# A change to a kernel

A Trainium2 kernel in raw Bass. Each change is traced through the code before it is run; then its result is given, and at the end why.

## The inputs

From the reference program:

~~~python
D_MODEL = 1024
BATCH = 1
SEQ = 1024
DEPTH = 1
HEAD_DIM = 64
N_SB_HEADS = 8
N_FOX_HEADS = 8
D_SB = N_SB_HEADS * HEAD_DIM
D_FOX = N_FOX_HEADS * HEAD_DIM
D_MIX = D_SB + D_FOX
D_IN = 3 * D_SB + 3 * D_FOX + D_MIX + N_FOX_HEADS
Q_BLOCK = 128
EPS = 1e-6
kernel_name = "hybrid_stickbreaking_fox_adaln"
_drawn_inputs = setup_inputs
def setup_inputs(seed: int = 0) -> dict:
    key = jax.random.key(seed)
    ks = jax.random.split(key, 12)
    x = jax.random.normal(ks[0], (BATCH, SEQ, D_MODEL), jnp.float32)
    c = jax.random.normal(ks[1], (BATCH, D_MODEL), jnp.float32)
    w_ada = jax.random.normal(ks[2], (DEPTH, D_MODEL, 3 * D_MODEL), jnp.float32) * (0.1 * D_MODEL ** -0.5)
    b_ada = jax.random.normal(ks[3], (DEPTH, 3 * D_MODEL), jnp.float32) * 0.02
    g_norm = 1.0 + 0.02 * jax.random.normal(ks[4], (DEPTH, D_MODEL), jnp.float32)
    w_in = jax.random.normal(ks[5], (DEPTH, D_MODEL, D_IN), jnp.float32) * (D_MODEL ** -0.5)
    b_f = (jnp.linspace(1.0, 6.0, N_FOX_HEADS, dtype=jnp.float32)[None, :]
           + 0.1 * jax.random.normal(ks[6], (DEPTH, N_FOX_HEADS), jnp.float32))
    g_grp = 1.0 + 0.02 * jax.random.normal(ks[7], (DEPTH, D_MIX), jnp.float32)
    w_out = jax.random.normal(ks[8], (DEPTH, D_MIX, D_MODEL), jnp.float32) * (D_MIX ** -0.5)
    g_final = 1.0 + 0.02 * jax.random.normal(ks[9], (D_MODEL,), jnp.float32)
    return {"x": x, "c": c, "w_ada": w_ada, "b_ada": b_ada, "g_norm": g_norm,
            "w_in": w_in, "b_f": b_f, "g_grp": g_grp, "w_out": w_out, "g_final": g_final}
def setup_inputs(seed=0):
    import zlib
    import numpy as np
    out = dict(_drawn_inputs(seed))
    spreads = {}
    factors = {'g_norm': 3.303, 'g_grp': 5.587, 'g_final': 2.848}
    for name, (base, spread) in spreads.items():
        noise = np.random.default_rng([zlib.crc32(name.encode()), seed]).standard_normal(out[name].shape)
        drawn = base * np.exp(spread * noise) if base else spread * noise
        out[name] = __import__('jax').numpy.asarray(drawn.astype(out[name].dtype))
    for name, factor in factors.items():
        out[name] = (out[name] * factor).astype(out[name].dtype)
    return out
~~~

## The kernel

This version passes the check below. Parts that the changes do not touch are left out, as marked.

~~~python
from contextlib import ExitStack
import numpy as np
import concourse.bass as bass
from concourse import mybir
def hybrid_trunk_kernel(nc, x, x_t, c, c_cols, w_ada_t, w_ada_first, const_cols, w_blocks, w_f, w_out, g_final, identity, out):
    fp32 = mybir.dt.float32
    fp32r = mybir.dt.float32r
    bf16 = mybir.dt.bfloat16
    ALU = mybir.AluOpType
    ACT = mybir.ActivationFunctionType
    P = 128
    SEQ, D = x.shape
    HD = 64
    DC = D // P
    TB = SEQ // P
    HALF = 512
    NHALF = SEQ // HALF
    N_TYPE = 512
    PAIRS = 2 * N_TYPE // P
    STEPS = 2 * TB
    UNITS = PAIRS * STEPS
    GROUPS = UNITS // 2
    EPS = 1e-6
    MASKED = -1e30
    SCALE = HD ** -0.5
    LOWEST = -3e38
    def is_sb(g):
        return (g // STEPS) % 2 == 0
    def unit(g):
        return g // STEPS, (g % STEPS) // TB, g % TB
    def pieces(g):
        n = (g % TB + 1) * P
        return [(a, min(a + HALF, n)) for a in range(0, n, HALF)]
    def tgroups(g):
        n = g % TB + 1
        return [(a, min(a + 4, n)) for a in range(0, n, 4)]
    def numbered(events):
        return {e: i + 1 for i, e in enumerate(events)}
    blocks = [(0, "q"), (0, "k"), (0, "v"), (-1, "f")]
    for p in range(PAIRS):
        if p + 1 < PAIRS:
            blocks += [(p + 1, "q"), (p + 1, "v"), (p + 1, "k"), (p, "g")]
        else:
            blocks += [(p, "g")]
    N_FIRST = 4
    FIRST_LO = (0, 3, 1, 2)
    PE_COLUMNS = 2
    DVE_ROWS = 3
    F_LO = 32
    F_LATER = 64
    units = [(0, "q", 0), (0, "k", 0), (0, "v", 0), (0, "v", 1), (-1, "f", 0), (-1, "f", 1), (0, "k", 1), (0, "q", 1)]
    units += [(p, kind, h) for p, kind in blocks[N_FIRST:] for h in range(NHALF)]
    block_no = {b: i for i, b in enumerate(blocks)}
    unit_no = {u: i for i, u in enumerate(units)}
    k_units = [i for i, u in enumerate(units) if u[1] == "k"]
    def w_block(p, kind):
        t, j = p % 2, p // 2
        group = 6 + t if kind == "g" else 3 * t + "qkv".index(kind)
        return w_blocks[group * (N_TYPE // P) + j]
    first_pieces = [(th, d) for th in range(NHALF) for d in range(DC)]
    all_units = list(range(UNITS))
    S_PIECE = numbered([(g, j) for g in all_units for j in range(len(pieces(g)))])
    SB_PIECE = numbered([(g, j) for g in all_units if is_sb(g) for j in range(len(pieces(g)))])
    FX_PIECE = numbered([(g, j) for g in all_units if not is_sb(g) for j in range(len(pieces(g)))])
    SB_UNIT = numbered([g for g in all_units if is_sb(g)])
    FX_UNIT = numbered([g for g in all_units if not is_sb(g)])
    piece_list = list(S_PIECE)
    SUMS_AT = 3
    def squares_added(p):
        return max(0, p - 1)
    FORGET_PARTS, FORGET_LOGS, FORGET_SCAN = (2, 4), 7, 10
    LO_BEHIND = (1, 5, 8, 13)
    K_SECOND, K_WHOLE = 10, 11
    V_NEXT, V_FIRST = (9, 10), 2
    t_items = []
    for g in all_units + [UNITS]:
        p, i = g // STEPS, g % STEPS
        if i in V_NEXT and p + 1 < PAIRS:
            t_items.append(("V", p + 1, V_NEXT.index(i)))
        if g == V_FIRST:
            t_items.append(("V", 0, 1))
        if g < UNITS and (p, i) == (PAIRS - 1, SUMS_AT):
            t_items.append(("SS", p - 1, 0))
        if g < UNITS and (p, i) == (PAIRS - 1, SUMS_AT + 1):
            t_items.append(("SS", p - 2, 0))
        if g == UNITS:
            t_items.append(("SS", p - 1, 0))
        if g < UNITS:
            t_items += [("T", g, j) for j in range(len(tgroups(g)))]
        if g == 0:
            t_items.append(("V", 0, 0))
    T_ITEM = numbered(t_items)
    T_HI = numbered([e for e in t_items if e[0] != "SS"])
    LO_UNITS = numbered([u for u in units if u[1] != "v"])
    LAST = PAIRS - 1
    Y_SPLIT = numbered([LAST - 1, LAST])
    jobs = [("w", h, m) for h in range(NHALF) for m in range(DC)]
    jobs += [("y", h, m) for m in range(LAST - 2) for h in range(NHALF)]
    job_steps = [(p, i) for p in (1, 3) for i in (1, 2, 5, 6, 8, 9, 10, 12)]
    job_steps += [(LAST - 2, i) for i in (1, 2, 4, 5, 6, 8, 9, 10, 11, 12)]
    JOB_AT = dict(zip(job_steps, range(len(jobs))))
    JOBS_BY = {p: sum(q <= p for q, _ in job_steps) for p in range(-1, PAIRS)}
    QUARTERS = 4
    QUARTER_AT = {(LAST - 1, 3 + 3 * k): k for k in range(QUARTERS)}
    STORED = 3
    sb_tiles = [(t + TB - STORED) % TB for t in range(TB)]
    sb_units = [(sb_tiles[t], h) for t, h in ((0, 0), (1, 0), (0, 1), (1, 1))]
    sb_units += [(t, h) for t in sb_tiles[2:] for h in range(2)]
    SB_FROM = 4
    SB_COUNTS = (1, 1, 1, 1, 2, 2, 2, 2, 1, 1, 1, 1)
    SB_AT = {i: range(sum(SB_COUNTS[:i - SB_FROM]), sum(SB_COUNTS[:i - SB_FROM + 1])) for i in range(SB_FROM, STEPS)}
    SB_NO = numbered(sb_units)
    X_AT = {1: (0,), 2: (1,), 3: (2, 3), 6: (4,)}
    x_tiles = x.rearrange("(t p) d -> t p d", p=P)
    out_tiles = out.rearrange("(t p) d -> t p d", p=P)
    ada_tiles = w_ada_t.rearrange("(n p) k -> n p k", p=P)
    wo_tiles = w_out.rearrange("(m p) n -> m p n", p=P)
    ctx = ExitStack()
    with ctx:
        def sb(name, shape, dt=fp32):
            return ctx.enter_context(nc.sbuf_tensor(name, shape, dt))
        def sem(name):
            return ctx.enter_context(nc.semaphore(name))
        y_dram = nc.dram_tensor("y_scratch", (PAIRS, P, SEQ), fp32, kind="Internal").ap()
        y_split_dram = nc.dram_tensor("y_split_scratch", (PAIRS, P, 2, SEQ), fp32, kind="Internal").ap()
        w_split_dram = nc.dram_tensor("w_split_scratch", (NHALF, 2, P, DC, HALF), fp32, kind="Internal").ap()
        c_dram = nc.dram_tensor("forget_scratch", (8, SEQ), fp32, kind="Internal").ap()
        sb_dram = nc.dram_tensor("sb_out_scratch", (TB, P, D), fp32, kind="Internal").ap()
        gate_dram = nc.dram_tensor("gate_scratch", (1, D), fp32, kind="Internal").ap()
# ... lines 130 to 148 left out
        stacks, (w_early, ada_early, x_row6, _, x_row7) = sb_with_early(
            "stacks", [P, 2, 2, 3, SEQ], [[P, 2, DC, P], [P, 3, SEQ], [P, SEQ], [P, 4, SEQ], [P, SEQ]])
        v_stack, (x_late,) = sb_with_early("v_stack", [P, 2, 2, TB, P], [[P, DC, HALF]])
        pt_hi, (squares_junk, root_diag, roots) = sb_with_early("pt_hi", [P, TB, 2 * P],
                                                                [[P, SEQ], [P, HALF], [P, HALF]])
# ... lines 154 to 157 left out
        U = [work[:, 0, :], work[:, 1, :]]
        R = [work[:, 2, :], work[:, 3, :]]
        CUM = [work[:, 4, :], work[:, 5, :]]
        VT = work[:, 6, :]
        O_T = work[:, 7, :]
        G_T = work[:, 8, :]
        sq_sum = sb("sq_sum", [P, 2, SEQ])
        spare = sb("spare", [P, 2, HALF])
        gate_half = spare[:, 0, :]
        o_shift = spare[:, 1, :].rearrange("p (s n) -> p s n", s=2)
        ident = sb("ident", [P, P])
        ident_r = sb("ident_r", [P, P], fp32r)
        ident_bf = sb("ident_bf", [P, P], bf16)
        mask_f = sb("mask_f", [P, 2, P])
        mask_bf = sb("mask_bf", [P, 2, P], bf16)
        ones_square = sb("ones", [P, P])
        ones = ones_square[:, 0:1]
        small = sb("small", [P, 200])
        c_parts = sb("c_parts", [P, 3, DC])
        ada = small[:, 0:24]
        b_ada_sb = small[:, 24:48]
        g_norm_sb = small[:, 48:56]
        g_grp_sb = small[:, 56:64]
        a_cols = small[:, 176:184]
        root_first = small[:, 184:185]
        ss_x = small[:, 72:80]
        shift = small[:, 192:200]
        rms_v = small[:, 80:96]
        rms_s = small[:, 96:112]
        rms_y = small[:, 112:128]
        rms_t = small[:, 128:144]
        ss_o = small[:, 144:160]
        b_f_sb = small[0:8, 64:65]
        row_max = small[:, 164:168]
        neg_max = small[:, 168:170]
        row_sum = small[:, 170:172]
        row_inv = small[:, 172:174]
        bf_neg = small[0:8, 174:175]
        ss_last = small[:, 175:176]
        psum = ctx.enter_context(nc.psum_tensor("psum", [P, 8, 512], fp32))
        PROJ = [psum[:, i, :] for i in range(8)]
        SCORE = [psum[:, 2, :], psum[:, 3, :], psum[:, 4, :]]
        TRANS = [psum[:, 5, :], psum[:, 6, :]]
        OUT = psum[:, 7, :]
        s_const = sem("s_const")
        s_x = [sem(f"s_x{i}") for i in range(TB)]
        s_ssx = sem("s_ssx")
        s_ssd = sem("s_ssd")
        s_ccol = sem("s_ccol")
        s_ccsig = sem("s_ccsig")
        s_ccact = sem("s_ccact")
        s_adap = sem("s_adap")
        s_xt = sem("s_xt")
        s_diag = sem("s_diag")
        s_rdown = sem("s_rdown")
        s_rall = sem("s_rall")
        s_xscaled = sem("s_xscaled")
        s_xchunk = [sem(f"s_xchunk{i}") for i in range(4)]
        s_xna = sem("s_xna")
        s_xnd = sem("s_xnd")
        s_hfull = sem("s_hfull")
        s_wa = [sem(f"s_wa{i}") for i in range(9)]
        s_c = sem("s_c")
        s_call = sem("s_call")
        s_csig = sem("s_csig")
        s_cact = sem("s_cact")
        s_ada = sem("s_ada")
        s_b1 = sem("s_b1")
        s_acol = sem("s_acol")
        s_rv = sem("s_rv")
        s_rs = sem("s_rs")
        s_rn = sem("s_rn")
        s_hhi = sem("s_hhi")
        s_hlo = sem("s_hlo")
        s_mask = sem("s_mask")
        s_maskb = sem("s_maskb")
        s_ones = sem("s_ones")
        s_wraw = sem("s_wraw")
        s_wearly = [sem(f"s_wearly{i}") for i in range(3)]
        s_fzero = sem("s_fzero")
        s_fhi = sem("s_fhi")
        s_whi = sem("s_whi")
        s_wlo = sem("s_wlo")
        s_wlof = sem("s_wlof")
        s_proj = sem("s_proj")
        s_phk = sem("s_phk")
        s_phi = sem("s_phi")
        s_plo = sem("s_plo")
        s_f = sem("s_f")
        s_fa = sem("s_fa")
        s_cum = sem("s_cum")
        s_cumb = sem("s_cumb")
        s_score = sem("s_score")
        s_sig = sem("s_sig")
        s_scan = sem("s_scan")
        s_logit = sem("s_logit")
        s_max = sem("s_max")
        s_exp = sem("s_exp")
        s_inv = sem("s_inv")
        s_prob = sem("s_prob")
        s_t = sem("s_t")
        s_thi = sem("s_thi")
        s_tfree = sem("s_tfree")
        s_pv = sem("s_pv")
        s_pvs = sem("s_pvs")
        s_pvd = sem("s_pvd")
        s_y = sem("s_y")
        s_sqa = sem("s_sqa")
        s_sq = sem("s_sq")
        s_yst = sem("s_yst")
        s_yhi = sem("s_yhi")
        s_ylo = sem("s_ylo")
        s_grow = sem("s_grow")
        s_jld = [sem(f"s_jld{i}") for i in range(2)]
        s_jsc = sem("s_jsc")
        s_jhi = sem("s_jhi")
        s_jlo = sem("s_jlo")
        s_qld = sem("s_qld")
        s_qhi = sem("s_qhi")
        s_qlo = sem("s_qlo")
        s_qst = sem("s_qst")
        s_jst = [sem(f"s_jst{i}") for i in range(2)]
        s_ypl = [sem(f"s_ypl{i}") for i in range(PAIRS - 2)]
        s_wol = [sem(f"s_wol{i}") for i in range(4)]
        s_zst = [sem(f"s_zst{i}") for i in range(STORED)]
        s_zld = [sem(f"s_zld{i}") for i in range(STORED)]
        s_wg = [sem(f"s_wg{i}") for i in range(4)]
        s_id = sem("s_id")
        s_gate = sem("s_gate")
        s_gst = sem("s_gst")
        s_row = sem("s_row")
        s_op = sem("s_op")
        s_opb = sem("s_opb")
        s_osb = sem("s_osb")
        s_oph = sem("s_oph")
        s_finh = sem("s_finh")
        s_fin = sem("s_fin")
        s_fsq = sem("s_fsq")
        s_done = sem("s_done")
        s_xr = [sem(f"s_xr{i}") for i in range(TB)]
        s_store = [sem(f"s_store{i}") for i in range(TB)]
        block = ctx.enter_context(nc.Block())
        def proj_bank(u):
            return (2, 3, 4, 0, 6, 6, 1, 7)[u] if u < 2 * N_FIRST else u % 2
        X_BANK = TRANS[0]
        X_PARTS = [slice(0, 2 * P), slice(2 * P, 4 * P), slice(4 * P, D)]
        def x_row(t):
            return (work[:, t, :] if t < 4 else (x_rows_late[:, 0, :], x_rows_late[:, 1, :], x_row6[:], x_row7[:])[t - 4])
        ROOT_BANK = 1
        def raw_of(b):
            return (w_raw[:], w_early[:, 0], w_early[:, 1], w_f_raw[:])[b] if b < N_FIRST else w_raw[:]
        def w_parts(b):
            if b in (2, 3, 4):
                flat = stacks[:, 1, :, :, :].rearrange("p h s (c n) -> p (h s) c n", n=P)
                return flat[:, 2 * (b - 2)], flat[:, 2 * (b - 2) + 1]
            return w_hi[:, b % 2], w_lo[:, b % 2]
        def ada_column_of(n):
            return n // 2 + DC * (n % 2) if n < 2 * DC else n
        def y_parts(m):
            kind, j = m % 2, m // 2
            if kind == 0 and j < 3:
                flat = stacks[:, 0, :, :, :].rearrange("p h s n -> p (h s) n")
                return flat[:, 2 * j + 1, :], flat[:, 2 * j, :]
            if kind == 0:
                flat = v_stack[:, 0, :, :, :].rearrange("p h b n -> p h (b n)")
                return flat[:, 0, :], flat[:, 1, :]
            if j < 2:
                return tuple(w[:, j].rearrange("p c n -> p (c n)") for w in (w_hi, w_lo))
            return stacks[:, 1, j - 2, 1, :], stacks[:, 1, j - 2, 0, :]
        w_flat = w_raw[:].rearrange("p c n -> p (c n)")
        GATE_LAST = w_flat
        Z = [G_T, R[0], R[1], VT, CUM[0], G_T, R[0], R[1]]
        RES = Z[STORED:] + [U[1], O_T, U[0]]
        SQUARES = U[0]
        def gate_of(p):
            return GATE_LAST if p == LAST else G_T
        ADA_SLOTS = [VT, O_T, G_T, ada_early[:, 0, :], ada_early[:, 1, :], ada_early[:, 2, :], CUM[1]]
        LATE_SLOTS = 2
        GATE_FROM = 1
        def ada_slot(n):
            return n % 7 if n < 2 * DC else 7 + n % LATE_SLOTS
        def ada_stage(n):
            if n < 2 * DC:
                return ADA_SLOTS[ada_slot(n)]
            slot = n % LATE_SLOTS
            return x_late[:, DC - 4 + 2 * slot:DC - 2 + 2 * slot, :].rearrange("p a n -> p (a n)")
        ADA_BANK = psum[:, 7, 0:PE_COLUMNS]
        def wait_column(engine, n):
            if n < PE_COLUMNS:
                engine.wait_ge(s_adap, n + 1)
            else:
                engine.wait_ge(s_ada, n + 1 - PE_COLUMNS)
        def ada_loads(n):
            return sum(ada_slot(m) == ada_slot(n) for m in range(n + 1))
        def ada_slot_before(n):
            return max((m for m in range(n) if ada_slot(m) == ada_slot(n)), default=None)
        @block.sync
        def _(sp):
            sp.dma_start(CUM[0][0:1, :], c[0:1, :]).then_inc(s_c, 16)
            def load_w(b):
                sp.wait_ge(s_wlo, 1 if b == N_FIRST else b)
                sp.dma_start(w_raw[:], w_block(*blocks[b])).then_inc(s_wraw, 16)
            def load_ada(n):
                if n == 6:
                    sp.wait_ge(s_cact, 1)
                before = ada_slot_before(n)
                if before is not None:
                    wait_column(sp, before)
                if n >= 2 * DC:
                    sp.wait_ge(s_xscaled, DC)
                src = (w_ada_first[n].rearrange("p c n -> p (c n)") if n < PE_COLUMNS
                       else ada_tiles[ada_column_of(n)])
                sp.dma_start(ada_stage(n), src).then_inc(s_wa[ada_slot(n)], 16)
            def load_x(t):
                sp.dma_start(x_row(t), x_tiles[t]).then_inc(s_x[t], 16)
            def load_x_chunks(j):
                sp.dma_start(x_late[:, 2 * j:2 * j + 2, :],
                             x_t[2 * j:2 * j + 2].rearrange("c p n -> p c n")).then_inc(s_xchunk[j], 16)
            for n in range(PE_COLUMNS):
                load_ada(n)
            for t in range(4):
                load_x(t)
            sp.dma_start(w_raw[:], w_block(0, "q")).then_inc(s_wraw, 16)
            sp.dma_start(w_early[:, 0], w_block(0, "k")).then_inc(s_wearly[0], 16)
            for n in range(PE_COLUMNS, 4):
                load_ada(n)
            sp.dma_start(w_early[:, 1], w_block(0, "v")).then_inc(s_wearly[1], 16)
            for n in range(4, 2 * DC):
                load_ada(n)
                if n in (5, 7, 9, 11):
                    load_x(n // 2 + 2)
            for j in range(4):
                load_x_chunks(j)
            load_w(N_FIRST)
            for n in range(2 * DC, 2 * DC + LATE_SLOTS):
                load_ada(n)
            def store_gate():
                sp.wait_ge(s_gate, 1)
                sp.dma_start(gate_dram.rearrange("a (b p) -> p (a b)", p=P), a_cols,
                             allow_slow_non_contiguous=True).then_inc(s_gst, 16)
            def load_job(n):
                kind, half, m = jobs[n]
                cols = slice(half * HALF, (half + 1) * HALF)
                slot = n % 2
                if (n - 1) // DC != n // DC and kind == "w":
                    sp.wait_ge(s_gst, 16)
# ... lines 404 to 409 left out
                if n >= 2:
                    sp.wait_ge(s_jst[slot], 16 * (n // 2))
                if kind == "y":
                    sp.wait_ge(s_yst, 16 * (m + 1))
                src = wo_tiles[m] if kind == "w" else y_dram[m]
                sp.dma_start(R[slot][:, 0:HALF], src[:, cols]).then_inc(s_jld[slot], 16)
            def store_job(n):
                kind, half, m = jobs[n]
                slot = n % 2
                sp.wait_ge(s_jlo, n + 1)
                dst = (w_split_dram[half, :, :, m, :].rearrange("s p n -> p s n") if kind == "w"
                       else y_split_dram[m, :, :, half * HALF:(half + 1) * HALF])
                sp.dma_start(dst, R[slot].rearrange("p (s n) -> p s n", s=2)).then_inc(s_jst[slot], 16)
            def quarter(k):
                width = SEQ // QUARTERS
                if k >= 1:
                    sp.wait_ge(s_qlo, k)
                    sp.dma_start(y_split_dram[LAST - 2, :, :, (k - 1) * width:k * width],
                                 gate_half.rearrange("p (s n) -> p s n", s=2)).then_inc(s_qst, 16)
                if k < QUARTERS:
                    if k == 0:
                        sp.wait_ge(s_jlo, 2 * DC)
                        sp.wait_ge(s_yst, 16 * (LAST - 1))
                    else:
                        sp.wait_ge(s_qst, 16 * k)
                    sp.dma_start(gate_half[:, 0:width],
                                 y_dram[LAST - 2, :, k * width:(k + 1) * width]).then_inc(s_qld, 16)
            def load_x_again(n):
                if n == 0:
                    sp.wait_ge(s_ylo, Y_SPLIT[LAST - 1])
                    for slot in range(2):
                        sp.wait_ge(s_jst[slot], 16 * len(range(slot, len(jobs), 2)))
                    sp.wait_ge(s_prob, LAST * STEPS)
                if n == 3:
                    sp.wait_ge(s_sq, squares_added(LAST - 1))
                if n == 4:
                    sp.wait_ge(s_logit, FX_PIECE[LAST * STEPS + TB - 1, 1])
                if n >= 5:
                    sp.wait_ge(s_zst[n - 5], 16)
                sp.dma_start(Z[n], x_tiles[sb_tiles[n]]).then_inc(s_xr[n], 16)
            def store_z(n):
                sp.wait_ge(s_osb, SB_NO[sb_tiles[n], 1])
                sp.dma_start(sb_dram[n], Z[n]).then_inc(s_zst[n], 16)
            def load_sb_y(m):
                for slot in range(2):
                    sp.wait_ge(s_jst[slot], 16 * (m + 1 + DC))
                flat = stacks[:, 0, :, :, :].rearrange("p h s n -> p (h s) n")
                sp.dma_start(flat[:, m:m + 2, :].bitcast(fp32), y_split_dram[m]).then_inc(s_ypl[m], 16)
            def load_sb_wo(half):
                rows = slice(0, DC // 2)
                cols = slice(half * HALF, (half + 1) * HALF)
                sp.wait_ge(s_score, S_PIECE[LAST * STEPS + 2 * half + 2, 0])
                sp.dma_start(h_lo[:, rows, cols].bitcast(fp32), w_split_dram[half, 0, :, rows, :]).then_inc(s_wol[half], 16)
                sp.dma_start(h_hi[:, rows, cols].bitcast(fp32), w_split_dram[half, 1, :, rows, :]).then_inc(s_wol[half], 16)
            pending = []
            for g in range(UNITS):
                p, i = g // STEPS, g % STEPS
                if g == 0:
                    load_w(N_FIRST + 1)
                b = N_FIRST + 4 * p + i // 4 + 1
                after_lo = N_FIRST + 4 * p + LO_BEHIND.index(i - 1) + 2 if i - 1 in LO_BEHIND else len(blocks)
                if is_sb(g) and after_lo < len(blocks):
                    load_w(after_lo)
                elif not is_sb(g) and i in (4, 8, 12) and b < len(blocks):
                    load_w(b)
                if p == 0 and GATE_FROM <= i < GATE_FROM + DC - LATE_SLOTS:
                    load_ada(2 * DC + LATE_SLOTS + i - GATE_FROM)
                if p == 0 and i == GATE_FROM + DC:
                    store_gate()
                if (p, i) in JOB_AT:
                    if len(pending) == 2:
                        store_job(pending.pop(0))
                    load_job(JOB_AT[p, i])
                    pending.append(JOB_AT[p, i])
                elif pending:
                    store_job(pending.pop(0))
                if not is_sb(g) and i == STEPS - 2 and p + 1 < PAIRS:
                    load_w(b + 1)
                if (p, i) in QUARTER_AT:
                    quarter(QUARTER_AT[p, i])
                if (p, i) == (LAST - 1, STEPS - 2):
                    sp.wait_ge(s_score, S_PIECE[LAST * STEPS - 1, 1])
                    for m in (0, 2, 4):
                        load_sb_y(m)
                if p == LAST:
                    if i == 0:
                        quarter(QUARTERS)
                    if i in (0, 2):
                        load_sb_wo(i // 2)
                    if i in X_AT:
                        for n in X_AT[i]:
                            load_x_again(n)
                    for n in SB_AT.get(i - 1, ()):
                        t, h = sb_units[n]
                        k = sb_tiles.index(t)
                        if h == 1 and k < STORED:
                            store_z(k)
                            load_x_again(k + 5)
                if i == 2 and 1 <= p < LAST:
                    sp.wait_ge(s_y, p)
                    sp.dma_start(y_dram[p - 1], G_T).then_inc(s_yst, 16)
                if g == FORGET_SCAN + 2:
                    sp.wait_ge(s_f, 2)
                    sp.dma_start(c_dram, CUM[0][0:8, :]).then_inc(s_cum, 16)
                    sp.wait_ge(s_cum, 16)
                if i == (3 if p else FORGET_SCAN + 2) and p % 2 == 0:
                    if p >= 2:
                        sp.wait_ge(s_logit, FX_PIECE[p * STEPS - 1, 1])
                    for a in range(2):
                        sp.dma_start(CUM[a], c_dram[p + a:p + a + 1, :].partition_broadcast(P)).then_inc(s_cumb, 16)
            def load_z(n):
                sp.wait_ge(s_zst[n], 16)
                sp.dma_start(RES[sb_tiles[n]], sb_dram[n]).then_inc(s_zld[n], 16)
            sp.wait_ge(s_logit, FX_PIECE[UNITS - 1, 1])
            sp.dma_start(CUM[1], g_final[0:1, :].partition_broadcast(P)).then_inc(s_row, 16)
            sp.wait_ge(s_t, T_ITEM["T", UNITS - 1, 1])
            load_z(0)
            sp.wait_ge(s_sq, squares_added(LAST))
            sp.wait_ge(s_y, PAIRS)
            load_z(1)
            sp.wait_ge(s_t, T_ITEM["SS", LAST, 0])
            load_z(2)
            sp.wait_ge(s_done, TB)
            sp.dma_start(out_tiles[TB - 1][:, 0:HALF], RES[TB - 1][:, 0:HALF]).then_inc(s_store[TB - 1], 16)
            for t in range(TB):
                sp.wait_ge(s_store[t], 16 if t < TB - 1 else 32)
        @block.gpsimd
        def _(pool):
# ... lines 538 to 561 left out
            def do_job(n):
                kind, half, m = jobs[n]
                slot = n % 2
                piece, hi = R[slot][:, 0:HALF], R[slot][:, HALF:2 * HALF]
                pool.wait_ge(s_jld[slot], 16 * (n // 2 + 1))
                if kind == "w":
                    pool.wait_ge(s_grow, 16 * (half + 1))
# ... lines 569 to 580 left out
            def load_y_parts(m):
                if m == LAST - 2:
                    pool.wait_ge(s_qst, 16 * QUARTERS)
                else:
                    for slot in range(2):
                        pool.wait_ge(s_jst[slot], 16 * (m + 1 + DC))
                if m < 4:
                    hi, lo = y_parts(m)
# ... lines 589 to 607 left out
            def gate_pair(p):
                pool.wait_ge(s_pvd, (p + 1) * STEPS // 2)
                pool.wait_ge(s_plo, LO_UNITS[p, "g", 1])
                nc.gpsimd.tensor_tensor(G_T, G_T, O_T, ALU.mult).then_inc(s_y, 1)
            def add_squares(p):
                pool.wait_ge(s_sqa, p + 1)
                nc.gpsimd.tensor_tensor(sq_sum[:, p % 2, :], sq_sum[:, p % 2, :], VT, ALU.add).then_inc(s_sq, 1)
# ... lines 615 to 658 left out
        def _(act):
# ... lines 660 to 669 left out
            def row_squares(t):
                act.wait_ge(s_x[t], 16)
                nc.scalar.activation(squares_junk[:] if t < 4 else x_row(t), x_row(t), ACT.Square,
                                     accum_out=ss_x[:, t:t + 1]).then_inc(s_ssx, 1)
            def x_roots(th):
                act.wait_ge(s_rv, th + 1)
                nc.scalar.activation(rms_s[:, 4 * th:4 * th + 4], rms_v[:, 4 * th:4 * th + 4],
                                     ACT.Sqrt).then_inc(s_rs, 1)
# ... lines 678 to 689 left out
            def roots_down():
                act.wait_ge(s_rdown, 1)
                nc.scalar.activation(roots[:], psum[:, ROOT_BANK, :], ACT.Copy).then_inc(s_rall, 1)
# ... lines 693 to 729 left out
            def proj_out(u, first=True, second=True):
                p, kind, th = units[u]
                bank = PROJ[proj_bank(u)]
                st = p % 2
                cols = slice(th * HALF, (th + 1) * HALF)
                if first:
                    act.wait_ge(s_proj, u + 1)
                if kind == "k":
                    for a in range(2):
                        src = bank[a * HD:(a + 1) * HD, :]
                        if a == 0 and first or a == 1 and second:
                            nc.scalar.activation(stacks[0:HD, st, a, 1, cols], src, ACT.Copy)
                            nc.scalar.activation(stacks[HD:P, st, a, 1, cols], src,
                                                 ACT.Copy).then_inc(s_phi if a else s_phk, 1)
                    return
                if not first:
                    return
                if kind == "q":
                    nc.scalar.activation(stacks[0:HD, st, 0, 0, cols], bank[0:HD, :], ACT.Copy, scale=SCALE)
                    nc.scalar.activation(stacks[0:HD, st, 1, 0, cols], bank[HD:P, :], ACT.Copy,
                                         scale=SCALE).then_inc(s_phi, 1)
                elif kind == "v":
                    if p >= 4:
                        act.wait_ge(s_sq, squares_added(p - 2))
                    nc.scalar.activation(VT[:, cols], bank, ACT.Copy).then_inc(s_phi, 1)
                elif kind == "g":
                    if p == LAST:
                        act.wait_ge(s_wlo, len(blocks))
                    elif p >= 1:
                        act.wait_ge(s_yst, 16 * p)
                    else:
                        act.wait_ge(s_f, 2)
                    nc.scalar.activation(gate_of(p)[:, cols], bank, ACT.Sigmoid).then_inc(s_phi, 1)
                else:
                    at = F_LATER * th + F_LO
                    nc.scalar.activation(CUM[1][0:8, cols], bank[at:at + 8, :], ACT.Copy).then_inc(s_phi, 1)
            def scores_out(g):
                for j, (a, e) in enumerate(pieces(g)):
                    if is_sb(g):
                        if j == 0 and g % STEPS < 2 and JOBS_BY[g // STEPS - 1] > 0:
                            n = JOBS_BY[g // STEPS - 1]
                            act.wait_ge(s_jst[g % 2], 16 * len(range(g % 2, n, 2)))
                        if j == 0 and g >= 2:
                            act.wait_ge(s_t, T_ITEM["T", g - 2, len(tgroups(g - 2)) - 1])
                        act.wait_ge(s_score, S_PIECE[g, j])
                        bank = SCORE[(S_PIECE[g, j] - 1) % 3][:, 0:e - a]
                        nc.scalar.activation(U[g % 2][:, a:e], bank, ACT.Sigmoid)
                        nc.scalar.activation(R[g % 2][:, a:e], bank, ACT.Sigmoid, scale=-1.0).then_inc(s_sig, 1)
                if not is_sb(g):
                    n = (g % TB + 1) * P
                    act.wait_ge(s_max, FX_UNIT[g])
                    nc.scalar.activation(U[g % 2][:, 0:n], U[g % 2][:, 0:n], ACT.Exp, bias=neg_max[:, g % 2:g % 2 + 1],
                                         accum_out=row_sum[:, g % 2:g % 2 + 1]).then_inc(s_exp, 1)
            def values_out(q):
                a = (q // (TB // 2)) % 2
                act.wait_ge(s_pv, q + 1)
                if q >= 2:
                    act.wait_ge(s_pvd, q - 1)
                nc.scalar.activation(o_shift[a * HD:(a + 1) * HD, q % 2, :], OUT[HD:P, 0:2 * P],
                                     ACT.Copy).then_inc(s_pvs, 1)
            def square_pair(p):
                act.wait_ge(s_pvd, (p + 1) * STEPS // 2)
                nc.scalar.activation(VT if p >= 2 else sq_sum[:, p, :], O_T, ACT.Square).then_inc(s_sqa, 1)
            def vt_out(p, j):
                n = T_ITEM["V", p, j]
                act.wait_ge(s_t, n)
                if (p, j) == (1, 0):
                    wait_column(act, 3 * DC - 1)
                bank = TRANS[(n - 1) % 2].rearrange("p (b d) -> p b d", d=P)
                for a in range(2):
                    last = nc.scalar.activation(v_stack[:, p % 2, a, 4 * j:4 * j + 4, 0:HD],
                                                bank[:, :, a * HD:(a + 1) * HD], ACT.Copy)
                last.then_inc(s_thi, 1)
# ... lines 803 to 811 left out
            def store(t):
                act.wait_ge(s_done, t + 1)
                act.dma_start(out_tiles[t], RES[t]).then_inc(s_store[t], 16)
# ... lines 815 to 867 left out
            def forget_abs():
                act.wait_ge(s_plo, LO_UNITS[-1, "f", 1])
                nc.scalar.activation(CUM[1][0:8, :], G_T[0:8, :], ACT.Abs, bias=b_f_sb).then_inc(s_fa, 1)
            def forget_below():
                act.wait_ge(s_f, 1)
                act.wait_ge(s_fa, 1)
                nc.scalar.activation(G_T[0:8, :], G_T[0:8, :], ACT.Relu, bias=bf_neg, scale=-1.0).then_inc(s_fa, 1)
# ... lines 875 to 883 left out
            for g in range(UNITS):
# ... lines 885 to 915 left out
                if g + 2 < UNITS and not scores_first:
                    scores_out(g + 2)
                if g == FORGET_PARTS[0]:
                    forget_abs()
                if g == FORGET_PARTS[1]:
                    forget_below()
                if g == FORGET_LOGS:
                    forget_logs()
            values_out(GROUPS - 1)
# ... lines 925 to 937 left out
        def _(dve):
# ... lines 939 to 953 left out
            def mean_square(v, ss, n):
                nc.vector.tensor_scalar(v, ss, 1.0 / n, EPS, ALU.mult, ALU.add).then_inc(s_rv, 1)
# ... lines 956 to 979 left out
            nc.vector.tensor_tensor(c_parts[:, 2, :], c_parts[:, 0, :], c_parts[:, 1, :], ALU.mult).then_inc(s_ccact, 1)
            def ada_column(n):
                stage = ada_stage(n)
                if n == PE_COLUMNS:
                    dve.wait_ge(s_cact, 1)
                dve.wait_ge(s_wa[ada_slot(n)], 16 * ada_loads(n))
                col = ada_column_of(n)
                nc.vector.tensor_tensor_reduce(out=stage, in0=stage, in1=CUM[0], scale=1.0, scalar=0.0,
                                               op0=ALU.mult, op1=ALU.add,
                                               accum_out=ada[:, col:col + 1]).then_inc(s_ada, 1)
# ... lines 990 to 1003 left out
            def scale_x(n):
# ... lines 1005 to 1007 left out
                dve.wait_ge(s_hlo, n - 1)
                nc.vector.scalar_tensor_tensor(out=spare[:, n % 2, :], in0=x_late[:, d, :], scalar=a_cols[:, d:d + 1],
                                               in1=roots[:], op0=ALU.mult, op1=ALU.mult).then_inc(s_xscaled, 1)
            def h_lo_piece(n):
# ... lines 1012 to 1021 left out
            def proj_out(u, first=True, second=True):
                p, kind, th = units[u]
                bank = PROJ[proj_bank(u)]
                st = p % 2
                cols = slice(th * HALF, (th + 1) * HALF)
                if kind == "v":
                    return
                if kind == "k":
                    for a in range(2):
                        if a == 0 and first or a == 1 and second:
                            if a == 0:
                                dve.wait_ge(s_phk, k_units.index(u) + 1)
                            else:
                                dve.wait_ge(s_phi, u + 1)
                            for half in range(2):
                                last = nc.vector.tensor_tensor(
                                    stacks[half * HD:(half + 1) * HD, st, a, 2, cols], bank[a * HD:(a + 1) * HD, :],
                                    stacks[0:HD, st, a, 1, cols].bitcast(fp32), ALU.subtract)
                            if a == 1:
                                last.then_inc(s_plo, 1)
                    return
                if not first:
                    return
                dve.wait_ge(s_phi, u + 1)
                if kind == "q":
                    for a in range(2):
                        last = nc.vector.scalar_tensor_tensor(
                            out=stacks[HD:P, st, a, 0, cols], in0=bank[a * HD:(a + 1) * HD, :], scalar=SCALE,
                            in1=stacks[0:HD, st, a, 0, cols].bitcast(fp32), op0=ALU.mult, op1=ALU.subtract)
                    last.then_inc(s_plo, 1)
                elif kind == "g":
                    gate = gate_of(p)[:, cols]
                    nc.vector.scalar_tensor_tensor(out=gate, in0=bank, scalar=g_grp_sb[:, p_col(p):p_col(p) + 1],
                                                   in1=gate, op0=ALU.mult, op1=ALU.mult).then_inc(s_plo, 1)
                else:
                    nc.vector.tensor_tensor(G_T[0:8, cols], bank[F_LATER * th:F_LATER * th + 8, :], CUM[1][0:8, cols],
                                            ALU.add).then_inc(s_plo, 1)
            def p_col(p):
                return (p % 2) * (PAIRS // 2) + p // 2
            def scores_out(g):
                n = (g % TB + 1) * P
                if is_sb(g):
                    dve.wait_ge(s_sig, SB_PIECE[g, len(pieces(g)) - 1])
                    nc.vector.tensor_tensor_scan(R[g % 2][:, 0:n][:, ::-1], R[g % 2][:, 0:n][:, ::-1],
                                                 R[g % 2][:, 0:n][:, ::-1], 1.0, ALU.mult,
                                                 ALU.bypass).then_inc(s_scan, 1)
                    return
                k = FX_UNIT[g]
                slot = g % 2
                if g % TB == 0:
                    dve.wait_ge(s_cumb, 32 * (g // (2 * STEPS) + 1))
                dve.wait_ge(s_t, T_ITEM["T", g - 2, len(tgroups(g - 2)) - 1])
                if k > 2:
                    dve.wait_ge(s_max, k - 2)
                for j, (a, e) in enumerate(pieces(g)):
                    dve.wait_ge(s_score, S_PIECE[g, j])
                    nc.vector.tensor_tensor_reduce(
                        out=U[slot][:, a:e], in0=SCORE[(S_PIECE[g, j] - 1) % 3][:, 0:e - a],
                        in1=CUM[unit(g)[1]][:, a:e], scale=1.0, scalar=LOWEST, op0=ALU.add, op1=ALU.max,
                        accum_out=row_max[:, 2 * slot + j:2 * slot + j + 1]).then_inc(s_logit, 1)
                dve.wait_ge(s_logit, FX_PIECE[g, len(pieces(g)) - 1])
                nc.vector.tensor_reduce(neg_max[:, slot:slot + 1], row_max[:, 2 * slot:2 * slot + len(pieces(g))],
                                        op=ALU.max, axis=mybir.AxisListType.X, negate=True).then_inc(s_max, 1)
            def inverse_sum(g):
                dve.wait_ge(s_exp, FX_UNIT[g])
                nc.vector.reciprocal(row_inv[:, g % 2:g % 2 + 1], row_sum[:, g % 2:g % 2 + 1]).then_inc(s_inv, 1)
            def values_out(q):
                a = (q // (TB // 2)) % 2
                qb = (2 * q) % TB
                dve.wait_ge(s_pvs, q + 1)
                if q % (STEPS // 2) == 0 and q > 0:
                    dve.wait_ge(s_sqa, q // (STEPS // 2))
                    dve.wait_ge(s_y, q // (STEPS // 2))
                nc.vector.tensor_tensor(O_T[a * HD:(a + 1) * HD, qb * P:(qb + 2) * P], OUT[0:HD, 0:2 * P],
                                        o_shift[a * HD:(a + 1) * HD, q % 2, :], ALU.add).then_inc(s_pvd, 1)
            def vt_out(p, j):
                n = T_ITEM["V", p, j]
                dve.wait_ge(s_thi, T_HI["V", p, j])
                bank = TRANS[(n - 1) % 2].rearrange("p (b d) -> p b d", d=P)
                for a in range(2):
                    last = nc.vector.tensor_tensor(v_stack[:, p % 2, a, 4 * j:4 * j + 4, HD:P],
                                                   bank[:, :, a * HD:(a + 1) * HD],
                                                   v_stack[:, p % 2, a, 4 * j:4 * j + 4, 0:HD].bitcast(fp32),
                                                   ALU.subtract)
                last.then_inc(s_tfree, 1)
# ... lines 1107 to 1130 left out
            def forget_scan():
                wait_column(dve, 3 * DC - 1)
                dve.wait_ge(s_fa, 4)
                nc.vector.tensor_tensor_scan(CUM[0][0:8, :], G_T[0:8, :], CUM[1][0:8, :], 0.0, ALU.add,
                                             ALU.add).then_inc(s_f, 1)
            def split_y(m, source):
                hi, lo = y_parts(m)
                n = Y_SPLIT[m]
                nc.vector.tensor_copy(hi, source).then_inc(s_yhi, 1)
                dve.wait_ge(s_yhi, n)
                nc.vector.tensor_tensor(lo, source, hi.bitcast(fp32), ALU.subtract).then_inc(s_ylo, 1)
            def columns(d):
                ada_column(2 * d)
                ada_column(2 * d + 1)
            def row_squares(t):
                dve.wait_ge(s_x[t], 16)
                if t >= 2:
                    dve.wait_ge(s_ssd, t - 1)
                nc.vector.tensor_tensor_reduce(out=sq_sum[:, t % 2, :], in0=x_row(t), in1=x_row(t), scale=1.0, scalar=0.0,
                                               op0=ALU.mult, op1=ALU.add,
                                               accum_out=ss_x[:, t:t + 1]).then_inc(s_ssd, 1)
            for t in range(2):
                row_squares(t)
            dve.wait_ge(s_csig, 1)
            nc.vector.tensor_tensor(CUM[0].rearrange("p (a n) -> p a n", a=2), psum[:, 0:2, :],
                                    CUM[1].rearrange("p (a n) -> p a n", a=2), ALU.mult).then_inc(s_cact, 1)
            for t in range(2, DVE_ROWS):
                row_squares(t)
            x_means(0)
            x_roots(0)
            scale_rows(0)
            for b in FIRST_LO[:3]:
                split_first_w(b)
            h_lo_piece(0)
            columns(1)
            split_first_w(FIRST_LO[3])
            scale_rows(1)
            columns(2)
            for n in range(1, 2 * DC):
                if n == DC:
                    scale_x(n)
                if n >= DC and n + 1 < 2 * DC:
                    scale_x(n + 1)
                h_lo_piece(n)
                if n == 2:
                    scale_rows(2)
                if n + 2 < DC:
                    columns(n + 2)
                if n == 4:
                    x_means(1)
                if n == 5:
                    x_roots(1)
                if n == DC:
                    proj_out(0)
                if n == DC + 1:
                    proj_out(1, second=False)
                if n == DC + 2:
                    proj_out(1, first=False)
            scores_out(0)
            scores_out(1)
            for u in range(N_FIRST - 1, 2 * N_FIRST - 2):
                proj_out(u)
            for g in range(UNITS):
                p, i = g // STEPS, g % STEPS
                if g + 1 < UNITS and not is_sb(g + 1):
                    inverse_sum(g + 1)
                u = 2 * N_FIRST + 8 * p + i // 2
                if p == LAST and i > SB_FROM:
                    for n in range(0 if i == SB_FROM + 1 else SB_AT[i].start, SB_AT[i].stop):
                        sb_part_out(n)
                if i in V_NEXT and p + 1 < PAIRS:
                    vt_out(p + 1, V_NEXT.index(i))
                if g == V_FIRST:
                    vt_out(0, 1)
                if g % 2 == 0 and g >= 2:
                    values_out(g // 2 - 1)
                if p == 0 and GATE_FROM <= i < GATE_FROM + DC:
                    ada_column(2 * DC + i - GATE_FROM)
                if p == 0 and i == GATE_FROM + DC:
                    wait_column(dve, 3 * DC - 1)
                    nc.vector.scalar_tensor_tensor(out=a_cols[:], in0=ada[:, 2 * DC:3 * DC], scalar=1.0,
                                                   in1=b_ada_sb[:, 2 * DC:3 * DC], op0=ALU.add,
                                                   op1=ALU.add).then_inc(s_gate, 1)
                if p == LAST and i == SUMS_AT:
                    squares_out(p - 1)
                    dve.wait_ge(s_tfree, T_ITEM["SS", LAST - 1, 0])
                    mean_square(rms_v[:, 0:TB], ss_o[:, 0:TB], N_TYPE)
                if p == LAST and i == SUMS_AT + 1:
                    squares_out(p - 2)
                    inverse_root(rms_y[:, 0:TB], rms_v[:, 0:TB], rms_s[:, 0:TB], rms_t[:, 0:TB], 3)
                pt_out(g)
                if i == K_SECOND and is_sb(g):
                    proj_out(u - 1, first=False)
                if g + 2 < UNITS:
                    scores_out(g + 2)
                if p == LAST and i == 1:
                    dve.wait_ge(s_y, LAST)
                    split_y(LAST - 1, G_T)
                if g == 0:
                    for first_u in range(2 * N_FIRST - 2, 2 * N_FIRST):
                        proj_out(first_u)
                    vt_out(0, 0)
                if p == LAST:
                    if i == 3:
                        proj_out(u - 1)
                        proj_out(u)
                elif i % 2 == 1 and u < len(units):
                    proj_out(u, second=is_sb(g) and i == K_WHOLE)
                if i % 2 == 0 and 2 * N_FIRST < u < len(units) + 1 and not (is_sb(g) and i in (K_SECOND, K_WHOLE + 1)):
                    proj_out(u - 1, first=False)
                if g == FORGET_SCAN:
                    forget_scan()
            values_out(GROUPS - 1)
            dve.wait_ge(s_pvd, GROUPS)
            dve.wait_ge(s_plo, LO_UNITS[LAST, "g", 1])
            nc.vector.tensor_tensor(GATE_LAST, GATE_LAST, O_T, ALU.mult).then_inc(s_y, 1)
            dve.wait_ge(s_y, PAIRS)
            split_y(LAST, GATE_LAST)
            squares_out(LAST)
            dve.wait_ge(s_tfree, T_ITEM["SS", LAST, 0])
            mean_square(rms_v[:, TB:2 * TB], ss_o[:, TB:2 * TB], N_TYPE)
            dve.wait_ge(s_rv, 4)
            inverse_root(rms_y[:, TB:2 * TB], rms_v[:, TB:2 * TB], rms_s[:, TB:2 * TB], rms_t[:, TB:2 * TB], 4)
            def add_parts(t):
                if t < TB - 1:
                    dve.wait_ge(s_op, t + 1)
                if sb_tiles.index(t) < STORED:
                    dve.wait_ge(s_zld[sb_tiles.index(t)], 16)
                elif t == 0:
                    dve.wait_ge(s_osb, len(sb_units))
                tile = RES[t].rearrange("p (a n) -> p a n", a=2)
                if t == TB - 1:
                    for half, in_psum, done in ((0, s_oph, s_finh), (1, s_op, s_fin)):
                        dve.wait_ge(in_psum, 1 if half == 0 else TB)
                        nc.vector.scalar_tensor_tensor(out=tile[:, half, :], in0=psum[:, 2 * (t % 4) + half, :],
                                                       scalar=rms_y[:, TB + t:TB + t + 1], in1=tile[:, half, :],
                                                       op0=ALU.mult, op1=ALU.add).then_inc(done, 1)
# ... lines 1268 to 1279 left out
            def final_norm(t):
                slot = t % 2
                inverse_root(row_inv[:, slot:slot + 1], row_max[:, slot:slot + 1], row_sum[:, slot:slot + 1],
                             neg_max[:, slot:slot + 1], 5 + t)
                for cols in [slice(0, D)] if t < TB - 1 else [slice(0, HALF), slice(HALF, D)]:
                    nc.vector.scalar_tensor_tensor(out=RES[t][:, cols], in0=RES[t][:, cols],
                                                   scalar=row_inv[:, slot:slot + 1], in1=CUM[1][:, cols],
                                                   op0=ALU.mult, op1=ALU.mult).then_inc(s_done, 1)
            dve.wait_ge(s_row, 16)
# ... lines 1289 to 1296 left out
        def _(pe):
# ... lines 1298 to 1308 left out
            def spread_roots():
                pe.wait_ge(s_ones, 1)
                pe.wait_ge(s_diag, 1)
                nc.tensor.matmul(psum[:, ROOT_BANK, :], ones_square[:], root_diag[:], start=True,
                                 stop=True).then_inc(s_rdown, 1)
            def ada_column(n):
                if n == 0:
                    pe.wait_ge(s_ccact, 1)
                pe.wait_ge(s_wa[ada_slot(n)], 16)
                for k in range(DC):
                    last = nc.tensor.matmul(ADA_BANK[:, n:n + 1], ada_stage(n)[:, k * P:(k + 1) * P],
                                            c_parts[:, 2, k:k + 1], start=(k == 0), stop=(k == DC - 1))
                last.then_inc(s_adap, 1)
            def first_bank(b, th):
                return PROJ[proj_bank(unit_no[blocks[b] + (th,)])]
# ... lines 1324 to 1531 left out
            for n in range(PE_COLUMNS):
                ada_column(n)
            turn_x(0)
            for n in range(2 * DC):
# ... lines 1536 to 1575 left out
def kernel(x, c, w_ada, b_ada, g_norm, w_in, b_f, g_grp, w_out, g_final):
    import concourse.bacc as bacc
    from concourse.bass_utils import run_bass_kernel_spmd
    def columns(v):
        return np.ascontiguousarray(np.asarray(v).reshape(-1, 128).T)
# ... lines 1581 to 1610 left out
    args = [nc.dram_tensor(n, a.shape, mybir.dt.from_np(a.dtype), kind="ExternalInput").ap()
            for n, a in arrays.items()]
    out = nc.dram_tensor("out_x", (seq, d), mybir.dt.float32, kind="ExternalOutput").ap()
# ... lines 1614 to 1617 left out
~~~

## The check

Each version is built for the chip and then run in the instruction-level simulator with its race detector on. The run must end, and the outputs must be finite and agree with the reference within bounds. A version can fail by a data race, a semaphore race, a deadlock, NaN or inf, wrong values, a read of memory that it has not written, or a refusal by the build. The simulator fills memory that was never written with NaN and refuses most reads of bytes that still belong to an earlier tile. The race detector takes semaphore waits and drains, with what follows from them, as order. Queue order serves between TensorE's matmuls and transposes, except in the row-tile case below; on another engine it does not order a compute instruction's write after an earlier compute instruction's read, whatever the distance. It also counts as data races, when nothing orders them, two engines on one PSUM bank and 32-partition quadrant, reads included; two matmuls from different row tiles of one tiling mode into one bank and quadrant; and two Pool instructions in which different Q7 cores both read or both write the same 16 partitions, the cores being counted from each operand's start partition. A wait on an engine's compute instruction covers its earlier compute instructions. Most reads of SBUF or PSUM bytes last written under another tensor's name are refused, padding included.

## Change 1, to the kernel above

~~~diff
--- before.py
+++ after.py
@@ -68,7 +68,7 @@
     SUMS_AT = 3
     def squares_added(p):
         return max(0, p - 1)
-    FORGET_PARTS, FORGET_LOGS, FORGET_SCAN = (2, 4), 7, 10
+    FORGET_PARTS, FORGET_LOGS, FORGET_SCAN = (2, 4), 6, 7
     LO_BEHIND = (1, 5, 8, 13)
     K_SECOND, K_WHOLE = 10, 11
     V_NEXT, V_FIRST = (9, 10), 2
@@ -216,7 +216,7 @@
         s_xna = sem("s_xna")
         s_xnd = sem("s_xnd")
         s_hfull = sem("s_hfull")
-        s_wa = [sem(f"s_wa{i}") for i in range(9)]
+        s_wa = [sem(f"s_wa{i}") for i in range(10)]
         s_c = sem("s_c")
         s_call = sem("s_call")
         s_csig = sem("s_csig")
@@ -332,15 +332,16 @@
         def gate_of(p):
             return GATE_LAST if p == LAST else G_T
         ADA_SLOTS = [VT, O_T, G_T, ada_early[:, 0, :], ada_early[:, 1, :], ada_early[:, 2, :], CUM[1]]
-        LATE_SLOTS = 2
-        GATE_FROM = 1
+        LATE_SLOTS = 3
+        GATE_AT = {1: 3, 2: 4, 3: 5, 4: 6, 7: 7}
+        GATE_DONE = 8
         def ada_slot(n):
             return n % 7 if n < 2 * DC else 7 + n % LATE_SLOTS
         def ada_stage(n):
             if n < 2 * DC:
                 return ADA_SLOTS[ada_slot(n)]
             slot = n % LATE_SLOTS
-            return x_late[:, DC - 4 + 2 * slot:DC - 2 + 2 * slot, :].rearrange("p a n -> p (a n)")
+            return x_late[:, DC - 6 + 2 * slot:DC - 4 + 2 * slot, :].rearrange("p a n -> p (a n)")
         ADA_BANK = psum[:, 7, 0:PE_COLUMNS]
         def wait_column(engine, n):
             if n < PE_COLUMNS:
@@ -466,15 +467,20 @@
                 p, i = g // STEPS, g % STEPS
                 if g == 0:
                     load_w(N_FIRST + 1)
+                if p == 0 and i == 1:
+                    for n in range(LATE_SLOTS, 2 * LATE_SLOTS):
+                        load_ada(2 * DC + n)
+                if p == 0 and i == 2:
+                    load_ada(2 * DC + 2 * LATE_SLOTS)
                 b = N_FIRST + 4 * p + i // 4 + 1
                 after_lo = N_FIRST + 4 * p + LO_BEHIND.index(i - 1) + 2 if i - 1 in LO_BEHIND else len(blocks)
                 if is_sb(g) and after_lo < len(blocks):
                     load_w(after_lo)
                 elif not is_sb(g) and i in (4, 8, 12) and b < len(blocks):
                     load_w(b)
-                if p == 0 and GATE_FROM <= i < GATE_FROM + DC - LATE_SLOTS:
-                    load_ada(2 * DC + LATE_SLOTS + i - GATE_FROM)
-                if p == 0 and i == GATE_FROM + DC:
+                if p == 0 and i == 3:
+                    load_ada(2 * DC + 2 * LATE_SLOTS + 1)
+                if p == 0 and i == GATE_DONE:
                     store_gate()
                 if (p, i) in JOB_AT:
                     if len(pending) == 2:
@@ -1188,6 +1194,8 @@
                     proj_out(1, first=False)
             scores_out(0)
             scores_out(1)
+            for n in range(LATE_SLOTS):
+                ada_column(2 * DC + n)
             for u in range(N_FIRST - 1, 2 * N_FIRST - 2):
                 proj_out(u)
             for g in range(UNITS):
@@ -1204,9 +1212,9 @@
                     vt_out(0, 1)
                 if g % 2 == 0 and g >= 2:
                     values_out(g // 2 - 1)
-                if p == 0 and GATE_FROM <= i < GATE_FROM + DC:
-                    ada_column(2 * DC + i - GATE_FROM)
-                if p == 0 and i == GATE_FROM + DC:
+                if p == 0 and i in GATE_AT:
+                    ada_column(2 * DC + GATE_AT[i])
+                if p == 0 and i == GATE_DONE:
                     wait_column(dve, 3 * DC - 1)
                     nc.vector.scalar_tensor_tensor(out=a_cols[:], in0=ada[:, 2 * DC:3 * DC], scalar=1.0,
                                                    in1=b_ada_sb[:, 2 * DC:3 * DC], op0=ALU.add,
~~~

### Trace

1. The hunks, in order.
- H1: `FORGET_LOGS` 7→6, `FORGET_SCAN` 10→7. Moves `forget_logs` (ACT), `forget_scan` (DVE, writes `CUM[0][0:8]`), and the SP store to `c_dram` plus the `CUM` broadcast from step 12 to step 9.
- H2: `s_wa` gets 10 semaphores.
- H3: `LATE_SLOTS` = 3, `GATE_AT`, `GATE_DONE` = 8; late slots are 7, 8, 9.
- H4: the late stage becomes `x_late[:, 2+2*slot : 4+2*slot]`, chunks 2..7 instead of 4..7.
- H5: SP loads columns 19, 20, 21 at i=1, 22 at i=2, 23 at i=3; `store_gate` at i=8.
- H6: DVE does columns 16, 17, 18 before `proj_out(3..5)`.
- H7: DVE does columns 19..22 at i=1..4, 23 at i=7, and `a_cols` at i=8.

2. Slots and counts. DC=8, STEPS=16. n%3 gives: 16→slot 1 (s_wa[8], chunks 4,5), 17→2 (s_wa[9], chunks 6,7), 18→0 (s_wa[7], chunks 2,3), 19→1, 20→2, 21→0, 22→1, 23→2. The preamble loop `range(2*DC, 2*DC+LATE_SLOTS)` now loads 16..18; H5 loads 19..23, each once. DVE order is 16..23 ascending, so `s_ada` = n−1 still names column n. `ada_loads`: 19→2, 22→3, 23→3. Index 9 exists by H2. The stage is 2×512 = 1024 wide, equal to `CUM[0]`.

3. Slot reuse. `load_ada(19)` has `wait_column(sp, 16)`, `s_ada` ≥ 15; 20 waits on 17, 21 on 18, 22 on 19, 23 on 20. Each semaphore carries one DMA at a time, and DVE waits for the full `16 * ada_loads(n)`. No overlap arises.

4. The new chunks 2,3 of `x_late`. Who reads them last? `scale_x` reads `x_late[:, d, :]` on DVE and increments `s_xscaled`; the printed calls are n=8..15, eight increments. `load_ada` has `sp.wait_ge(s_xscaled, DC)`, which covers all eight reads, and those reads cover the chunk DMAs (their waits sit in the left-out lines of `scale_x`). The bytes are written under the name `x_late`, so the read is of its own tensor.

5. Aliasing with `v_stack`. `x_late` is the early view of `v_stack` [P,2,2,8,128] = 4096 words, the same as 8×512. Flat offset = st·2048 + a·1024 + b·128. Chunks 4..7 are words 2048..4095, st=1. Chunks 2,3 are words 1024..2047, which is `v_stack[:, 0, 1]`. The layout comes from `sb_with_early`, left out, but equal sizes leave no other placement. The guard in ACT `vt_out` is `if (p, j) == (1, 0): wait_column(act, 3*DC-1)`, only for st=1. `vt_out(0, 0)` writes `v_stack[:, 0, a, 0:4, 0:HD]` for a=0,1, so words 1024..1535 in part; `vt_out(0, 1)` at g=2 writes blocks 4..7, words 1536..2047.

6. Is slot 0 finished before pair 0's values land there? Column 18 is loaded in the SP preamble and reduced in place on DVE after `scores_out(1)`. ACT `vt_out(0,0)` waits only `s_t` for item ("V",0,0), which follows ("T",0,·). Whether a chain of waits places it after column 18 depends on PE lines left out. DVE's own `vt_out(0,0)` comes later on the same queue.

7. Column 21 decides. SP issues `load_ada(21)` at i=1, after `wait_column(sp, 18)`, `s_xscaled` and, earlier, `load_w(5)` with `s_wlo` ≥ 5 and columns 16, 17. None of these printed waits names `s_thi`, `s_tfree`, `s_t` or `s_pv`. The DMA writes all words 1024..2047. Conversely, ACT `vt_out(0,0)` and DVE `vt_out(0,0)` (at g=0, waits `s_thi`) wait on no `s_wa[7]`. DVE first waits `s_wa[7]` ≥ 32 at i=3, after its `vt_out(0,0)` and `vt_out(0,1)`. ACT's write at step 0 cannot be after that wait, since DVE at g=0 waits on it. So the DMA of column 21 is not before `vt_out(0,0)`. Could it be after? Column 18 completes on DVE before the g loop, ahead of DVE's `vt_out(0,0)`, so the DMA is not after that instruction either, unless `s_wlo` ≥ 5 comes later; its producer is left out, and even then `vt_out(0,1)` at g=2 stays unordered with the DMA: DVE issues it before the i=3 wait, and column 19, which DVE needs at i=1, is loaded behind the same `s_wlo` ≥ 5. Two writes to the same bytes, a DMA and an engine, have no order.

8. What follows if the run went on. `ada_column(21)` at i=3 reads a stage partly overwritten under the name `v_stack`, then overwrites head 1's values, which PE reads from step 10 on. These would be a foreign-name read and wrong values. The order in time matters: DVE `vt_out(0,0)` reads `v_stack[:, 0, 1, 0:4, 0:HD]`; if the DMA lands between ACT's write and that read, the read meets `x_late` bytes. The DMA write itself conflicts with ACT's write first, so the race precedes that refusal in either order: DMA first, then ACT's write is the unordered one.

9. Deadlock among the new waits? DVE columns 16..18 need SP past `load_w(N_FIRST)`, `s_wlo` ≥ 1, and `s_xscaled` ≥ 8, all given by DVE earlier (`split_first_w`, `scale_x`). Column 19 at i=1 needs `load_w(5)` issued, `s_wlo` ≥ 5; column 16 at i=1 of the old code did not, column 18 at i=3 did. The producer of the fifth count is left out. Column 23 lies behind `load_w(6)` at i=2 (`s_wlo` ≥ 6) and is needed at i=7. No cycle shows in the printed lines.

10. H1. `forget_scan` at g=7 has `wait_column(dve, 23)`; `ada_column(23)` is earlier in the same step, so the wait is met and `CUM[0]` is no longer read when the scan writes it. `s_fa` ≥ 4 comes from `forget_logs` at ACT step 6. SP at g=9 waits `s_f` ≥ 2, stores, waits `s_cum`, then overwrites `CUM[a]`; the condition `i == FORGET_SCAN + 2` moves with it. ACT's gate write for p=0 waits `s_f` ≥ 2, now met sooner. `a_cols` at i=8 waits column 23, and `store_gate` waits `s_gate`. These close.

11. Weighing. The third late slot lies on `v_stack[:, 0, 1]`, which pair 0 fills at steps 0 and 2, and the load of column 21 has no order with those writes on any schedule. The foreign-name read and wrong values come after it; a deadlock through `s_wlo` is only possible. The forecast is a data race on `x_late` chunks 2,3 against `v_stack`.

Verdict before the run: it fails with a data race (chance of passing: 3 in 100).

### Result

The version failed with a data race.

~~~text
RaceCondition: Single-core race (core 0)
WRITE(v_stack) without proper synchronization with prior op WRITE(v_stack_early0_54) that updates s_wa7 to 32, but this WRITE only waited on s_wa7 >= 16. The prior op is SDMA packets on HWDGE queue of SP (qSPDynamicHW) engines 0,1,2,3,4,5,6,7,8,9,10,11,12,13,14,15 (#39 on engine 0).
Prior Instruction I-123 :  SP DMACopy wait:S[s_xscaled]>=8 out=[dt.float32@v_stack_early0_54_set+1024:[[4096, 128], [1, 1024]]] in=[dt.float32@in_w_ada_t_set+2752512:[[1024, 128], [1, 1024]]] queue=qSPDynamicHW mode=Copy oob_is_err=True cce_op=AluOpType.bypass single_packet=False ant_dge_precooked=True  update:S[s_wa7]+=16
Current Instruction I-1246 : ACT Activation out=[dt.float32r@v_stack_set+1024:[[4096, 128], [128, 4], [1, 64]]] in=[dt.float32@psum_set+3136:[[4096, 128], [128, 4], [1, 64]], 0, 1, 0] func=ActivationFunctionType.Copy  update:S[s_thi]++1
~~~

## Trying a fix

Step 7 found it: I-123, column 21 (offset 2752512 is row 21 * 128), sets `s_wa7` to 32, while ACT's `vt_out(0, 0)`, I-1246, has only 16, column 18's count. A repair must keep loads after column 18 off chunks 2,3.

~~~diff
--- before.py
+++ after.py
@@ -337,9 +337,12 @@
         GATE_DONE = 8
         def ada_slot(n):
-            return n % 7 if n < 2 * DC else 7 + n % LATE_SLOTS
+            if n < 2 * DC:
+                return n % 7
+            k = n - 2 * DC
+            return 7 + (k + 1) % LATE_SLOTS if k < LATE_SLOTS else 8 + (k + 1) % 2
         def ada_stage(n):
             if n < 2 * DC:
                 return ADA_SLOTS[ada_slot(n)]
-            slot = n % LATE_SLOTS
+            slot = ada_slot(n) - 7
             return x_late[:, DC - 6 + 2 * slot:DC - 4 + 2 * slot, :].rearrange("p a n -> p (a n)")
         ADA_BANK = psum[:, 7, 0:PE_COLUMNS]
~~~

Slot 7 now serves column 18 alone, whose count of 16 the ACT write had already inherited. Slot 8 takes 16, 19, 21, 23 and slot 9 takes 17, 20, 22; each load waits for its predecessor. Column 21's load now waits for column 19 at step 1 and is needed at step 3, so no cycle shows. The remaining risk is the earlier forget chain, whose helpers are partly left out; passing is likely. Chance of passing: 82 in 100.

The patched version passed the check.

The patched version passed, so the new slot map is free of races and deadlock in the simulator; it was not run on a chip. It cures the fault: after column 18 nothing is staged in chunks 2,3. It gives up that slot's reuse, and column 21's load waits for column 19 instead of 18. "A repair must keep loads after column 18 off chunks 2,3" is too strong: reducing column 21 earlier, with a chain of waits that holds ACT's write in `vt_out(0, 0)` until then, would also order it. H1 was not run alone.

## Why change 1 failed

The checker's rule decides it: two writes to the same bytes, one by a DMA and one by an engine, need a chain of semaphore waits or drains between them. Before the change the late stages were chunks 4..7, `v_stack[:, 1]`, guarded by `if (p, j) == (1, 0): wait_column(act, 3 * DC - 1)`. A chip would be harmed too: column 21 and head 1's values share bytes while both are needed, so one corrupts the other in any order.

The trace in hindsight. Steps 5 and 7 decide the case, and they hold. Step 5 inferred the layout from equal sizes because `sb_with_early` is left out; the +1024 offsets confirm it. Step 6's doubt is settled: ACT's write has inherited the wait for column 18's load, and the patched version, which still stages column 18 there, passes. Step 7's doubt on `s_wlo` ≥ 5 is settled: it does not order the pair. Step 9 rested on a left-out producer; the patched version keeps columns 19 to 21 behind `load_w(5)` and column 23 behind `load_w(6)`, and it ends. Step 10's reading of H1 stands in the patched version. Step 8's later faults were not run, and the patched version has no such overlap.

To carry over. When a staging slot is added or moved inside an early view of another buffer, work out which index range of the later tensor the new words fall on, and check that the wait guarding that tensor's first write covers that range, and every load into the slot with its last use, unless that load is itself ordered after the last use of the later tensor's words.
